# A change to a kernel

A Trainium2 kernel in raw Bass. Each change is traced through the code before it is run; then its result is given, and at the end why.

## The inputs

From the reference program:

~~~python
D_MODEL = 1024
BATCH = 1
SEQ = 512
DEPTH = 1
CHUNK = 64
EPS = 1e-6
D_CONV = D_MODEL
CONV_K = 31
SSM_EXPAND = 2
D_INNER = SSM_EXPAND * D_MODEL
SSM_HEADDIM = 64
SSM_HEADS = D_INNER // SSM_HEADDIM
SSM_GROUPS = 4
SSM_HPG = SSM_HEADS // SSM_GROUPS
SSM_STATE = 128
SSM_CONV_K = 4
N_BRANCHES = 2
IN_GLU = 2 * D_CONV
IN_Z = D_INNER
IN_XBC = D_INNER + 2 * SSM_GROUPS * SSM_STATE
IN_DT = SSM_HEADS
IN_GATE = N_BRANCHES * D_MODEL
D_IN_PROJ = IN_GLU + IN_Z + IN_XBC + IN_DT + IN_GATE
MOE_GROUPS = 8
MOE_EXPERTS_PER_GROUP = 8
N_EXPERTS = MOE_GROUPS * MOE_EXPERTS_PER_GROUP
MOE_TOP_K = 2
D_FF_EXPERT = D_MODEL // 2
MOE_BLOCK = 128
DEPTH_2 = 2
HEAD_DIM = 64
SB_HEADS = 8
SB_WIDTH = SB_HEADS * HEAD_DIM
NSA_HEADS = 8
NSA_KV_HEADS = 2
NSA_GROUP = NSA_HEADS // NSA_KV_HEADS
NSA_WIDTH = NSA_HEADS * HEAD_DIM
NSA_KV_WIDTH = NSA_KV_HEADS * HEAD_DIM
NSA_BRANCHES = 3
CMP_LEN = 32
CMP_STRIDE = 16
CMP_HIDDEN = 256
SEL_BLOCK = 64
SEL_TOP_N = 8
WINDOW = 512
def setup_inputs(seed=0):
    out = dict(first_inputs(seed))
    for name, value in second_inputs(seed + 1).items():
        if name != "x":
            out[name + "_2"] = value
    return out
def setup_inputs(seed=0):
    import zlib
    import numpy as np
    out = dict(_drawn_inputs(seed))
    spreads = {}
    factors = {'b_ada': 2.82,
     'norm1_g': 8.0,
     'cv_dw_b': 8.0,
     'cv_ln_g': 8.0,
     'cv_ln_b': 8.0,
     'ssm_conv_b': 8.0,
     'd_skip': 16.03,
     'ssm_norm_g': 8.0,
     'norm2_g': 6.066,
     'b_grp': 8.0,
     'b_er': 8.0,
     'norm_g_2': 5.763,
     'q_norm_g_2': 8.0,
     'k_norm_g_2': 8.0,
     'cmp_pe_2': 3.986,
     'cmp_b1_2': 8.0}
    for name, (base, spread) in spreads.items():
        noise = np.random.default_rng([zlib.crc32(name.encode()), seed]).standard_normal(out[name].shape)
        drawn = base * np.exp(spread * noise) if base else spread * noise
        out[name] = jnp.asarray(drawn.astype(out[name].dtype))
    for name, factor in factors.items():
        out[name] = (out[name] * factor).astype(out[name].dtype)
    return out
~~~

## The kernel

This version passes the check below. Parts that the changes do not touch are left out, as marked.

~~~python
import itertools
import math
from contextlib import ExitStack
import concourse.bass as bass
from concourse import mybir
F32 = mybir.dt.float32
I32 = mybir.dt.int32
U32 = mybir.dt.uint32
ALU = mybir.AluOpType
ACT = mybir.ActivationFunctionType
AX_X = mybir.AxisListType.X
P = 128
T = 512
NT = T // P
D = 1024
KD = D // P
EPS = 1e-6
CONV_K, SSM_K = 31, 4
D_INNER, HEADS, HD, GROUPS, STATE = 2048, 32, 64, 4, 128
KI = D_INNER // P
# ... lines 21 to 27 left out
NEXP, NGRP, EPG, FF, TOPK = 64, 8, 8, 512, 2
NASG = T * TOPK
WIN = 32
LAYERS, SBH, NH, KVH = 2, 8, 8, 2
CMP_LEN, CMP_STRIDE, CMP_HID = 32, 16, 256
NCMP = (T - CMP_LEN) // CMP_STRIDE + 1
SCALE = HD ** -0.5
OFF = {0: 512, 2: 896, 1: 1024}
OFFW = {i: P * (NT - 1 - i) for i in OFF}
PACK = 1280
# ... lines 38 to 51 stand in the diff
    _n = 0
    for _kind, _count in _kinds:
        AFTER[_kind] = _n
# ... lines 55 to 62 left out
def build(nc, a, out):
    ctx = ExitStack()
    with ctx:
        sems = {}
        def S(name):
            if name not in sems:
                sems[name] = ctx.enter_context(nc.semaphore(name))
            return sems[name]
        def sb(name, cols, dt=F32):
            return ctx.enter_context(nc.sbuf_tensor(name, [P, cols], dt))
        PS = ctx.enter_context(nc.psum_tensor("PS", [P, 8, 512], F32))
# ... lines 74 to 76 left out
        xT_ = sb("xT", KD * T)
        nT_ = sb("nT", KD * T)
        S0 = sb("S0", 8192)
        S1 = sb("S1", 8448)
        TAIL = sb("TAIL", 10752)
        SQ_ = sb("SQ", 2 * T)
        RSTD = sb("RSTD", T)
        COL = sb("COL", 512)
# ... lines 85 to 91 stand in the diff
        above = sb("above", P)
        ntri = sb("ntri", P)
        nones = sb("nones", P)
        bd64 = sb("bd64", P)
        fold = sb("fold", WIN)
        DT_, AD_, LS = sb("DT", P), sb("AD", P), sb("LS", 2 * P)
        DTB, ALG = sb("DTB", HEADS), sb("ALG", HEADS)
        DSK = sb("DSK", KI)
        WDT_ = sb("WDT", KD * HEADS)
        def v3(ap, n):
            return ap.rearrange("p (a b) -> p a b", b=n)
        xT, nT, SQ = v3(xT_[:, :], T), v3(nT_[:, :], T), v3(SQ_[:, :], T)
# ... lines 104 to 113 left out
        XS = v3(S0[:, :], T)
        XD = v3(S1[:, 0:8192], D_INNER)
        BC = v3(S2, T)
# ... lines 117 to 134 left out
        SPARE = sb("SPARE", 3)
# ... lines 136 to 233 left out
        YG = v3(S0[:, :], D)
# ... lines 235 to 249 left out
        def table(eng, row, e, lo, hi):
            return eng.value_load(TAB[0:1, bass.ds(NEXP * row + e, 1)], min_val=lo, max_val=hi)
        def window(start, i):
            return bass.ds(nc.s_assert_within(start + WIN * i, 0, NASG, skip_runtime_bounds_check_because="its rows are its expert's"), WIN)
        ROW_START, ROW_NWIN, ROW_BEFORE, ROW_END = range(4)
        MAXW = NEXP + NASG // WIN
        def sp_moe(sp):
            def load(b, j, e):
                w = [a["w1"], a["w3"], a["w2"]][j][0]
                src = w[bass.ds(e, 1)].rearrange("o (p k) n -> (o p) (k n)", p=P)
                dst = expert_slot(b, j)
                sem = S(f"slab{(NSLAB1 + RING_AT[j]) % NSLOT}_landed") if b == 0 else S(f"odd{j}_landed")
                sp.dma_start(dst, src).then_inc(sem, 16)
            for n, j in enumerate((2, 0, 1)):
                _, sem, value = slabs[NSLAB1 - NSLOT + n]
                sp.wait_ge(S(sem), value)
                load(0, j, 0)
            sp.wait_ge(S("scattered"), 16 * 8)
            sp.wait_ge(S("vector_milestone"), AFTER["tab_ready"] + 1)
            sp.wait_ge(S("vector_milestone"), AFTER["route_done"] + 1)
            load(1, 0, 1)
            load(1, 1, 1)
            sp.wait_ge(S("transposed"), AFTER["sorted_turned"] + 16)
            load(1, 2, 1)
            with sp.Fori(1, NEXP // 2) as m:
                for b in range(2):
                    e = 2 * m + b
                    end = table(sp, ROW_END, e - 2, 1, MAXW)
                    sp.wait_ge(S("h_mm"), CREDIT + end)
                    load(b, 0, e)
                    load(b, 1, e)
                    sp.wait_ge(S("y_part"), CREDIT + end)
                    load(b, 2, e)
            sp_second(sp)
        def pool_moe(pool):
# ... lines 285 to 287 left out
            pool.iota(IOI, [[1, NEXP]], base=0, channel_multiplier=0).then_inc(S("iota_ready"), 1)
# ... lines 289 to 298 left out
            with pool.Fori(0, NEXP) as e:
                start = table(pool, ROW_START, e, 0, NASG)
                nwin = table(pool, ROW_NWIN, e, 1, T // WIN)
                before = table(pool, ROW_BEFORE, e, 0, MAXW)
                with pool.Fori(0, nwin) as i:
                    w = before + i
                    pool.wait_ge(S("yo_act"), CREDIT + w + 1)
                    pool.wait_ge(S("y_stored"), 16 * w + 16)
                    pool.dma_start(y_d[window(start, i), :].rearrange("r (t c) -> t r c", c=256), YO).then_inc(S("y_stored"), 16)
            pool.wait_ge(S("vector_milestone"), AFTER["rows_complete"] + 1)
# ... lines 309 to 315 stand in the diff
            for t in range(NT):
                for k in range(KD):
                    if t == 0:
                        pe.wait_ge(S("n2_ready"), k + 1)
                    m = mm(PS[:, 0, 72 * t:72 * t + 72], nT[:, k, P * t:P * t + P], WR[:, k, :], k == 0, k == KD - 1)
            m.then_inc(S("router_product"), 1)
            for n in range(8):
# ... lines 323 to 325 left out
                else:
                    pe.wait_ge(S("rstd_root"), 7)
# ... lines 328 to 359 left out
            with pe.Fori(0, NEXP // 2) as m_:
                for b in range(2):
# ... lines 362 to 366 left out
                    with pe.Fori(0, nwin) as i:
                        w = before + i
                        pe.wait_ge(S("xw_ready"), w + 1)
                        pe.wait_ge(S("ht_ready"), CREDIT + w)
# ... lines 371 to 377 left out
                        pe.wait_ge(S("ht_ready"), CREDIT + w + 1)
                        pe.transpose(PS[:, 1, 0:P], HR, ident[:, :]).then_inc(S("ht_turned"), 1)
                        pe.wait_ge(S("hts_ready"), CREDIT + w + 1)
                        expert_landed(pe, b, 2, m_)
                        pe.wait_ge(S("yo_act"), CREDIT + w)
                        for j in range(4):
                            for t in range(4):
# ... lines 385 to 403 stand in the diff
            act.dma_start(WR[:, :, 0:NGRP], cols(a["w_grp"][0], 0, NGRP)).then_inc(S("router_landed"), 16)
            act.dma_start(WR[:, :, NGRP:72], cols(a["w_er"][0], 0, NEXP)).then_inc(S("router_landed"), 16)
            act.wait_ge(S("norm_scaled"), AFTER["n2_scaled"] + KD)
# ... lines 407 to 425 left out
                act.activation(XR[:, 0:4, P * j:P * j + P], v3(PS[:, 4, :], P), ACT.Copy).then_inc(S("xr_act"), 1)
            act.wait_ge(S("vector_milestone"), AFTER["angles_ready"] + 1)
# ... lines 428 to 433 stand in the diff
                before = table(act, ROW_BEFORE, e, 0, MAXW)
                with act.Fori(0, nwin) as i:
                    w = before + i
                    act.wait_ge(S("h_mm"), CREDIT + w + 1)
                    act.activation(HS, PS[:, 0, 0:P], ACT.Silu).then_inc(S("hs_ready"), 1)
# ... lines 439 to 448 stand in the diff
            dve.wait_ge(S("router_landed"), 32)
            link(dve.tensor_copy(IOF, IOI))
# ... lines 451 to 474 left out
            dve.wait_ge(S("scalar_milestone"), AFTER["gexp"] + NT)
            dve.wait_ge(S("scalar_milestone"), AFTER["eexp"] + 1)
# ... lines 477 to 484 left out
            dve.tensor_reduce(NWC[0:NEXP, :], CMPT[0:NEXP, :], AX_X, ALU.add).then_inc(S("vector_milestone"), 1)
# ... lines 486 to 496 left out
            dve.memset(SPARE[:, 2:3], 0.0).then_inc(S("vector_milestone"), 1)
# ... lines 498 to 503 left out
            with dve.Fori(0, NEXP // 2) as m_:
                for b in range(2):
# ... lines 506 to 509 left out
                    with dve.Fori(0, nwin) as i:
                        w = before + i
                        dve.wait_ge(S("h_mm"), CREDIT + w)
# ... lines 513 to 515 left out
                        dve.tensor_tensor(HR, HS, PS[:, 0, P:2 * P], ALU.mult).then_inc(S("ht_ready"), 1)
                        dve.wait_ge(S("ht_turned"), w + 1)
                        dve.tensor_copy(HT, v3(PS[:, 1, 0:P], WIN)).then_inc(S("hts_ready"), 1)
            total = table(dve, ROW_END, NEXP - 1, 1, MAXW)
# ... lines 520 to 539 stand in the diff
        SQL, RTL, PJL, MGL = 15, 8, 31, 32
        W_KC, W_KW, W_NZ = 4 * 512 + 512, 4 * 512 + 512 + 512, 3352
        SBQ, SBK = v3(S0[:, 0:2048], T), v3(S0[:, 2048:4096], T)
        SBV, YA = v3(S0[:, 4096:6144], 512), v3(S0[:, 6144:8192], T)
        NQ, YB = v3(S1[:, 0:2048], T), v3(S1[:, 2048:4096], T)
        KSD, KWD = v3(S1[:, 4096:5120], T), v3(S1[:, 5120:6144], T)
        VS, VW = v3(S1[:, 6144:6656], P), v3(S1[:, 6656:7168], P)
        NA = T + NCMP
        COS, COSC = S1[:, 7168:7168 + T], S1[:, 7168 + T:7168 + NA]
        SIN, SINC = S1[:, 7712:7712 + T], S1[:, 7712 + T:7712 + NA]
        RP = S1[:, 8256:8384]
# ... lines 551 to 556 stand in the diff
        KC2 = TAIL[:, 6400:8448].rearrange("p (y g t) -> p y g t", y=2, g=KVH)
        XB_ = TAIL[:, 8448:8448 + 2 * 16 * 64].rearrange("p (y l n) -> p y l n", y=2, l=16)
        HTOK = TAIL[:, 4608:4864]
        HID = TAIL[:, 6144:6144 + 248].rearrange("p (y h n) -> p y h n", y=2, h=2)
        KCR, KCD = TAIL[:, 10432:10494], v3(TAIL[:, 10496:10624], 64)
        VC = v3(TAIL[0:64, 10624:10752], HD)
        PT_ = TAIL[:, 0:2048].rearrange("p (u b s) -> p u b s", u=2, b=2)
# ... lines 564 to 572 left out
        MXS = v3(TAIL[:, 2320:2324], 2)
        RS = v3(TAIL[:, 2324:2332], 2)
# ... lines 575 to 579 left out
        RK, RTM, PANG = TAIL[:, 8960:9504], TAIL[:, 9504:10048], TAIL[:, 10048:10592]
        PCOL = TAIL[:, 10592:10593]
        PS2 = PSF
        def slot2(j):
            return slot(SLAB2 + j)
        def landed2(eng, L, j):
            i = SLAB2 + j
            eng.wait_ge(S(f"slab{i % NSLOT}_landed"), 16 * (i // NSLOT + 1) + 96 * L)
        def sp_second(sp):
# ... lines 589 to 606 left out
            per = {"pj": PJL, "hid": 3, "mg": MGL, "xo": KD}
            for L in range(LAYERS):
                steps = plan(L)
                for j, (src, n, _, _) in enumerate(steps):
                    if j >= NSLOT:
                        _, _, sem, value = steps[j - NSLOT]
# ... lines 613 to 619 stand in the diff
                sp.wait_ge(S("out_rows"), 2 * t + 2)
                sp.dma_start(out[0].rearrange("(t p) d -> p t d", p=P)[:, t, :], OUTB[:, t, :]).then_inc(S("stored"), 16)
            sp.wait_ge(S("stored"), 16 * NT)
# ... lines 623 to 630 left out
        UNITS = 32
        def unit(u):
# ... lines 633 to 638 stand in the diff
                pool.wait_ge(S("const_set"), 15 + L)
                pool.affine_select(out=FUTURE[:, 384:512], in_=FUTURE[:, 384:512], compare_op=ALU.is_ge, fill=1e30, base=0,
# ... lines 641 to 646 left out
                        pool.tensor_scalar(PB[:, u % 4, b, 0:n], PB[:, u % 4, b, 0:n], RS[:, u % 4, b:b + 1],
                                           GT[:, t, g0:g0 + 1], ALU.mult, ALU.mult).then_inc(S("ps_ready"), 1)
# ... lines 649 to 658 stand in the diff
                        for k in range(KD):
                            m = mm(PS[:, j % 4, n * i:n * i + n], nT[:, k, P * t:P * t + P], w[:, k, c:c + n],
# ... lines 661 to 667 left out
                def head_squares(q):
                    pe.wait_ge(S("square_ready"), SQB + SQL * L + KD + q + 1)
                    mm(PS[:, 4, :], bd64[:, :], SQ[:, q % 2, :], True, True).then_inc(S("square_used"), 1)
# ... lines 671 to 685 left out
                def compressed_keys():
# ... lines 687 to 691 left out
                    m.then_inc(S("cmp_product"), 1)
                def compressed_values():
# ... lines 694 to 699 left out
                    m.then_inc(S("cmp_product"), 1)
                def compressed_squares():
                    pe.wait_ge(S("square_ready"), SQB + SQL * L + 15)
                    mm(PS[:, 4, 0:62], bd64[:, :], SQ[:, 0, 0:62], True, True).then_inc(S("square_used"), 1)
                def between(j):
# ... lines 705 to 714 left out
                        compressed_values()
                    if j == 15:
# ... lines 717 to 722 stand in the diff
                    if j >= 4:
# ... lines 724 to 733 stand in the diff
                        m = tokens(j, s, c, P, range(NT))
                    else:
                        m = tokens(j, s, P, P + 24, (c, c + 1))
                    m.then_inc(S("pj"), 1)
                    between(j)
                def z_scores(h):
# ... lines 740 to 743 left out
                    elif h == 0:
                        pe.wait_ge(S("pj_evac"), PJL * L + PJL)
# ... lines 746 to 754 left out
                def z_sums(h):
# ... lines 756 to 767 left out
                    m.then_inc(S("sums"), 1)
# ... lines 769 to 877 left out
                for n in range(KD):
                    if n % 4 == 0:
                        landed2(pe, L, 16 + n // 4)
                        w = v3(slot2(16 + n // 4), 512)
                    if n >= 2:
                        pe.wait_ge(S("xo_ready"), KD + KD * L + n - 1)
                    for k in range(KD):
                        if n == 0:
# ... lines 886 to 891 stand in the diff
                if n >= 4:
                    pe.wait_ge(S("out_rows"), n - 3)
                for k in range(4):
# ... lines 895 to 901 stand in the diff
                    q = sq[0]
                    act.wait_ge(S("square_used"), SQB + SQL * L + (q - 1 if q >= 1 else 0))
# ... lines 904 to 913 stand in the diff
                for y in range(2):
# ... lines 915 to 924 stand in the diff
                    j[0] += 1
                def head_square(q):
                    act.wait_ge(S("pj_evac"), PJL * L + j[0])
# ... lines 928 to 931 left out
                def hidden_silu():
                    act.wait_ge(S("hid"), 3 * L + 3)
                    for y in range(2):
                        for hc in range(2):
                            act.activation(HID[:, y, hc, :], PS[:, 7, P * hc + 64 * y:P * hc + 64 * y + 62], ACT.Silu,
                                           bias=LP[:, 44 + 2 * y + hc:45 + 2 * y + hc]).then_inc(S("hid_ready"), 1)
                def values_gates(t):
                    act.wait_ge(S("pj"), PJL * L + j[0] + 1)
                    src = v3(PS[:, j[0] % 4, 0:2 * (P + 24)], P + 24)
# ... lines 941 to 947 stand in the diff
                    if c:
                        lroot(4, HD)
                    head_square(c)
                for y in range(2):
                    act.wait_ge(S("pj"), PJL * L + j[0] + 1)
                    for g in range(KVH):
                        src = PS[64 * g:64 * g + 64, j[0] % 4, :]
                        act.activation(KC2[0:64, y, g, :], src, ACT.Copy).then_inc(S("kc2"), 1)
                        act.activation(KC2[64:P, y, g, 0:T - 1], src[:, 1:T], ACT.Copy) \
                            .then_inc(S("pj_evac") if g else S("kc2"), 1)
# ... lines 958 to 968 left out
                act.wait_ge(S("cmp_product"), 2 * L + 1)
# ... lines 970 to 972 left out
                act.wait_ge(S("cmp_product"), 2 * L + 2)
# ... lines 974 to 989 left out
                def soft(h):
# ... lines 991 to 993 left out
                    if h >= 2:
                        act.wait_ge(S("sums"), SBH * L + h - 1)
                    act.activation(G, PS2[:, b:b + PACK], ACT.Abs).then_inc(S("soft"), 1)
                    act.wait_ge(S("soft"), 2 * (SBH * L + h) + 1)
                    act.activation(G, G, ACT.Exp, scale=-1.0).then_inc(S("soft"), 1)
                    act.wait_ge(S("soft"), 2 * (SBH * L + h) + 2)
                    act.activation(G, G, ACT.Ln, bias=1.0).then_inc(S("soft_ready"), 1)
                def weights(h):
                    b = 1536 * (h % 2)
                    act.wait_ge(S("sums"), SBH * L + h + 1)
# ... lines 1004 to 1019 left out
                def cmp_exp(c):
                    act.wait_ge(S("sc_shift"), 4 * L + c + 1)
                    act.activation(SC3, SC3, ACT.Exp, scale=-1.0).then_inc(S("sc_exp"), 1)
                act.wait_ge(S("ya_ready"), 4 * L + 4)
                cmp_exp(0)
                for u in range(UNITS + 3):
                    if u >= 3:
                        pt_copy(u - 3)
                    if u < UNITS:
# ... lines 1029 to 1031 left out
                        for b in range(2):
                            act.wait_ge(S("max_ready"), 2 * (UNITS * L + u) + b + 1)
                            act.activation(PB[:, u % 4, b, 0:n], PS[:, 2 * (u % 2) + b, 0:n], ACT.Exp,
                                           bias=MXS[:, u % 2, b:b + 1], scale=-1.0, accum_out=RS[:, u % 4, b:b + 1]) \
# ... lines 1036 to 1038 left out
                for br in range(2):
                    for n in range(KD):
                        jj = 16 * br + n
                        act.wait_ge(S("mg"), MGL * L + jj + 1)
                        if br:
                            act.wait_ge(S("merged"), CREDIT + 2 * KD * L + n + 1)
# ... lines 1045 to 1047 left out
                    for n in range(KD):
                        jj = 16 * br + 8 + n
                        act.wait_ge(S("mg"), MGL * L + jj + 1)
# ... lines 1051 to 1061 stand in the diff
            link2(dve.tensor_reduce(RK[:, 0:32], v3(PF, CMP_STRIDE), AX_X, ALU.add))
            link2(dve.tensor_tensor(RTM[:, 0:NCMP], RK[:, 0:NCMP], RK[:, 1:NCMP + 1], ALU.add))
            link2(dve.tensor_scalar(RTM[:, 0:NCMP], RTM[:, 0:NCMP], 1.0 / CMP_LEN, PCOL[:, 0:1], ALU.mult, ALU.mult))
            link2(dve.tensor_copy(PANG[:, T:NA], RTM[:, 0:NCMP]))
            magic = 1.5 * 2.0 ** 23
            k_, r_ = RK[:, 0:NA], RTM[:, 0:NA]
            link2(dve.tensor_scalar(k_, PANG[:, 0:NA], 1.0 / (2 * math.pi), magic, ALU.mult, ALU.add))
# ... lines 1069 to 1072 left out
            src = PANG[:, 0:NA]
            for c in (c1, c2, c3):
                link2(dve.scalar_tensor_tensor(out=r_, in0=k_, scalar=-c, in1=src, op0=ALU.mult, op1=ALU.add))
                src = r_
            lim = 3.1415925
            link2(dve.tensor_scalar(PANG[:, 0:NA], r_, lim, -lim, ALU.min, ALU.max))
            link2(dve.tensor_scalar(r_, r_, math.pi / 2, None, ALU.add))
            link2(dve.tensor_scalar(k_, r_, math.pi, -2 * math.pi, ALU.is_gt, ALU.mult))
            link2(dve.tensor_tensor(r_, r_, k_, ALU.add))
            link2(dve.tensor_scalar(r_, r_, lim, -lim, ALU.min, ALU.max))
            for b in range(2):
                hi = slice(64 * b + 32, 64 * b + 64)
# ... lines 1085 to 1091 stand in the diff
                chain.base = LAYER_STEPS * L
                ln = chain.link
                norms = [0]
                def lrstd(cols_=T):
                    norms[0] += 1
# ... lines 1097 to 1114 stand in the diff
                        ln(dve.tensor_tensor(tmp[to], src[of], sin[of], ALU.mult))
                    ln(dve.tensor_tensor(src, src, cos, ALU.mult))
                def blocks():
                    dve.wait_ge(S("pj_evac"), PJL * L + 10)
                    ln(dve.memset(XB_[:, :, :, 2 * NCMP:64], 0.0))
# ... lines 1120 to 1132 left out
                for q in range(6):
                    if q == 4:
                        blocks()
                    src_ = NQ[:, q, :] if q < 4 else KRAW[:, q - 4, :]
# ... lines 1137 to 1140 left out
                    dve.memset(SPARE[:, 0:1], 0.0).then_inc(S("rstd_used"), 1)
# ... lines 1142 to 1153 left out
                dve.memset(SPARE[:, 0:1], 0.0).then_inc(S("rstd_used"), 1)
# ... lines 1155 to 1171 left out
                def diag(h):
                    b = 1536 * (h % 2)
                    dve.wait_ge(S("sums"), SBH * L + h + 1)
# ... lines 1175 to 1265 left out
                    dve.tensor_tensor(xT[:, n, :], xT[:, n, :], PS[:, 4 + n % 2, :], ALU.add).then_inc(S("xo_ready"), 1)
# ... lines 1267 to 1305 left out
            pool.sem_inc(S("xo_ready"), KD)
# ... lines 1307 to 1390 left out
        def _(pe):
            def mm(o, l, r, start, stop):
                return pe.matmul(o, l, r, start=start, stop=stop)
            stat = [0]
            def stats(bank, n, lhs=ones, first=True, last=True):
                for k in range(n):
                    pe.wait_ge(S("square_ready"), stat[0] + 1)
                    mm(PS[:, bank, :], lhs[:, :], SQ[:, stat[0] % 2, :], first and k == 0, last and k == n - 1) \
                        .then_inc(S("square_used"), 1)
                    stat[0] += 1
# ... lines 1401 to 1543 left out
            pe.wait_ge(S("scalar_milestone"), AFTER["cums_copied"] + 2)
# ... lines 1545 to 1564 left out
            def group_sum(g):
                pe.wait_ge(S("zsq_used"), 4 * g + 4)
                mm(PS[:, 3 + g % 2, :], ones[:, :], ZACC[:, g % 2, :], True, True).then_inc(S("zsum"), 1)
            pe.wait_ge(S("u_ready"), 7)
            for c in range(KI):
# ... lines 1570 to 1576 left out
                if c % 4 == 1 and c > 4:
                    if c // 4 >= 3:
                        pe.wait_ge(S("rstd_root"), 1 + c // 4 - 2)
                    group_sum(c // 4 - 1)
            pe.wait_ge(S("rstd_root"), 1 + 2)
            group_sum(3)
            pe.wait_ge(S("z_silu"), KI)
            pe.wait_ge(S("rstd_root"), 1 + 4)
            for n in range(KD):
                cb = n // 4
                if n % 4 == 0:
# ... lines 1588 to 1596 left out
                    for kh in range(2):
                        landed(pe, s + 1 + kh)
                        w = v3(slot(s + 1 + kh), 512)
                        pe.wait_ge(S("norm_scaled"), AFTER["yn_ready"] + KI)
# ... lines 1601 to 1628 left out
            mm(PS[:, 4, :], ones[:, :], VSUM, True, True).then_inc(S("mean_mm"), 1)
            cv_chunks(0, nT, range(1, 4))
            pe.wait_ge(S("vsq_used"), KD)
            mm(PS[:, 5, :], ones[:, :], ZACC[:, 0, :], True, True).then_inc(S("var_mm"), 1)
# ... lines 1633 to 1644 left out
            stats(4, KD)
            pe_moe(pe, mm, stats)
        @block.scalar
        def _(act):
            for t, r0, src in vec_rows:
                n = src.shape[0]
# ... lines 1651 to 1667 stand in the diff
            act.activation(COL[:, :], PS[:, 0, :], ACT.Copy).then_inc(S("scalar_milestone"), 1)
            act.activation(PECOL[:, :], PS[:, 7, 128:192], ACT.Copy).then_inc(S("scalar_milestone"), 1)
            act.wait_ge(S("scalar_milestone"), AFTER["cols_ready"] + 1)
            act.wait_ge(S("const_set"), 12)
            act.activation(SCP[:, :, 0], COL[:, C_C:C_C + KD], ACT.Silu).then_inc(S("scalar_milestone"), 1)
# ... lines 1673 to 1684 left out
            for k in range(KD):
                act.wait_ge(S("norm_scaled"), AFTER["n1_scaled"] + k + 1)
                act.activation(nT[:, k, :], nT[:, k, :], ACT.Identity, bias=MOD[:, k:k + 1]).then_inc(S("n1_ready"), 1)
            for c in range(KX + 1):
# ... lines 1689 to 1694 left out
                if c == 2:
# ... lines 1696 to 1699 left out
                    act.wait_ge(S("scalar_milestone"), AFTER["dt_soft"] + 1)
                    act.activation(LS[:, 0:P], LS[:, 0:P], ACT.Exp, scale=-1.0).then_inc(S("scalar_milestone"), 1)
                    act.wait_ge(S("scalar_milestone"), AFTER["dt_soft"] + 2)
                    act.activation(LS[:, 0:P], LS[:, 0:P], ACT.Ln, bias=1.0).then_inc(S("scalar_milestone"), 1)
# ... lines 1704 to 1716 left out
                if c >= 1:
                    act.wait_ge(S("xbc_conv"), c)
                    dst = XS[:, c - 1, :] if c - 1 < KI else BC[:, c - 1 - KI, :]
                    act.activation(dst, CA[:, (c - 1) % 2, :], ACT.Silu, bias=COL[:, C_SCB + c - 1:C_SCB + c]) \
                        .then_inc(S("xbc_done"), 1)
            for h in range(HEADS):
                E_ = head_tile(h)
                row_landed(act, h)
                for i in (0, 2, 1):
                    act.activation(E_[:, OFF[i]:OFF[i] + OFFW[i]], E_[:, OFF[i]:OFF[i] + OFFW[i]], ACT.Exp,
                                   bias=LS[:, P + 32 * i + h:P + 32 * i + h + 1])
# ... lines 1728 to 1736 left out
            for c in range(KI + 1):
# ... lines 1738 to 1742 left out
                if c >= 1:
# ... lines 1744 to 1746 left out
                    act.activation(ZQ[:, (c - 1) % 3, :], XS[:, c - 1, :], ACT.Square).then_inc(S("zsq_ready"), 1)
# ... lines 1748 to 1759 left out
            for k in range(KD):
# ... lines 1761 to 1767 left out
                act.activation(ZQ[:, k % 3, :], VB[:, k, :], ACT.Square).then_inc(S("vsq_ready"), 1)
# ... lines 1769 to 1771 left out
            for k in range(KD):
                act.wait_ge(S("norm_scaled"), AFTER["v_scaled"] + k + 1)
# ... lines 1774 to 1786 left out
        def _(dve):
            link = Chain(dve, S("dve_step")).link
            norms = [0]
# ... lines 1790 to 1793 left out
            def scaled(dst, src, gain, sem, used=False):
                dve.scalar_tensor_tensor(out=dst, in0=src, scalar=gain, in1=RSTD[:, :], op0=ALU.mult, op1=ALU.mult) \
                    .then_inc(S(sem), 1)
            def norm_done(sem, value):
                dve.wait_ge(S(sem), value)
                dve.memset(SPARE[:, 0:1], 0.0).then_inc(S("rstd_used"), 1)
# ... lines 1800 to 2003 left out
~~~

## The check

Each version is built for the chip and then run in the instruction-level simulator with its race detector on. The run must end, and the outputs must be finite and agree with the reference within bounds. A version can fail by a data race, a semaphore race, a deadlock, NaN or inf, wrong values, a read of memory that it has not written, or a refusal by the build. The simulator fills memory that was never written with NaN and refuses most reads of bytes that still belong to an earlier tile.

## Change 1, to the kernel above

~~~diff
--- before.py
+++ after.py
@@ -38,14 +38,15 @@
 SLAB = 4096
 CREDIT = 1
 CREDITED = ("h_mm", "ht_ready", "hts_ready", "yo_act", "y_part", "xo", "merged")
-LAYER_STEPS = 110
+LAYER_STEPS = 109
+TURN_ORDER = (0, 7, 1, 2, 3, 4, 5, 6)
 C_BADA, C_N1, C_DWB, C_LNG, C_LNB, C_N2, C_FIN, C_NG2, C_C = 0, 48, 56, 64, 72, 80, 88, 96, 112
 C_SCB, C_SNG, C_CB1, C_SCW, C_DWW = 120, 144, 160, 168, 264
 AFTER = {}
 for _kinds in (
     (("xbc_product", 24), ("glu_product", 16), ("z_product", 16), ("cvout_product", 16), ("mix_product", 8)),
     (("vec_turned", 6), ("x_turned", 8), ("xs_turned", 16), ("n2_turned", 8), ("sorted_turned", 16), ("moe_turned", 8), ("out_turned", 8)),
-    (("cols_ready", 2), ("silu_c_ready", 1), ("a_exp", 1), ("dt_soft", 3), ("cums_copied", 2), ("gexp", 4), ("eexp", 1), ("sines", 2)),
+    (("cols_ready", 2), ("silu_c_ready", 1), ("a_exp", 1), ("dt_soft", 3), ("cums_copied", 2), ("gexp", 4), ("eexp", 1), ("sines", 3)),
     (("mod_ready", 1), ("dt_sum", 1), ("ad_ready", 1), ("mod_rest", 1), ("gmax_ready", 1), ("ediff_ready", 1), ("cnt_ready", 1), ("windows_ready", 1), ("pos_ready", 1), ("tab_ready", 1), ("route_done", 1), ("angles_ready", 1), ("rows_complete", 1)),
     (("n1_scaled", 8), ("yn_ready", 16), ("v_scaled", 8), ("n2_scaled", 8), ("x2_ready", 8)),
 ):
@@ -85,7 +86,7 @@
         PECOL = sb("PECOL", 64)
         HG = sb("HG", 8)
         MOD = sb("MOD", 64)
-        EPSC = sb("EPSC", 1)
+        EPSC = sb("EPSC", 2)
         ident, ones = sb("ident", P), sb("ones", P)
         tri = sb("tri", 512)
         below = sb("below", P)
@@ -309,7 +310,7 @@
             for n in (0, 4, 1, 5, 2, 6, 3, 7):
                 pool.indirect_dma_start(out=YG[:, n, :], out_offset=None, in_=y_d[0:NASG, :],
                                         in_offset=bass.IndirectOffsetOnAxis(ap=POS[:, n:n + 1], axis=0)) \
-                    .then_inc(S("gathered"), 16)
+                    .then_inc(S(f"gathered{n % NT}"), 16)
             pool_second(pool)
         def pe_moe(pe, mm, stats):
             pe.wait_ge(S("router_landed"), 32)
@@ -385,19 +386,15 @@
                                 m = mm(PS[WIN * t:WIN * t + WIN, 2, 0:256], HT[:, j, :], w2[:, j, 256 * t:256 * t + 256],
                                        j == 0, j == 3)
                         m.then_inc(S("y_part"), 1)
-            for k in range(KD):
-                if k == 0:
-                    pe.wait_ge(S("moe_rows"), NT)
-                if k >= 2:
-                    pe.wait_ge(S("h2_ready"), k - 1)
-                else:
-                    total = table(pe, ROW_END, NEXP - 1, 1, MAXW)
-                    pe.wait_ge(S("ht_ready"), CREDIT + total)
-                    pe.wait_ge(S("hts_ready"), CREDIT + total)
-                for t in range(NT):
-                    m = pe.transpose(PS[:, k % 2, P * t:P * t + P], YG[:, t, P * k:P * k + P], ident[:, :])
-                m.then_inc(S("transposed"), 1)
-            stats(4, KD)
+            total = table(pe, ROW_END, NEXP - 1, 1, MAXW)
+            pe.wait_ge(S("ht_ready"), CREDIT + total)
+            pe.wait_ge(S("hts_ready"), CREDIT + total)
+            for t in range(NT):
+                pe.wait_ge(S("moe_rows"), t + 1)
+                for k in TURN_ORDER:
+                    m = pe.transpose(PS[:, k, P * t:P * t + P], YG[:, t, P * k:P * k + P], ident[:, :])
+                    if t == NT - 1:
+                        m.then_inc(S("transposed"), 1)
             pe_second(pe, mm, stats)
         def act_moe(act, square, root):
             act.wait_ge(S("ssm_product"), 16)
@@ -428,6 +425,7 @@
             act.wait_ge(S("transposed"), AFTER["sorted_turned"] + 16)
             act.activation(S1[:, 7168:7168 + NA], RTM[:, 0:NA], ACT.Sin).then_inc(S("scalar_milestone"), 1)
             act.activation(S1[:, 7712:7712 + NA], PANG[:, 0:NA], ACT.Sin).then_inc(S("scalar_milestone"), 1)
+            act.activation(BOTH_SQ, FIN_SQ, ACT.Sqrt, bias=EPSC[:, 0:1]).then_inc(S("scalar_milestone"), 1)
             act.wait_ge(S("vector_milestone"), AFTER["tab_ready"] + 1)
             with act.Fori(0, NEXP) as e:
                 nwin = table(act, ROW_NWIN, e, 1, T // WIN)
@@ -439,10 +437,11 @@
                     act.wait_ge(S("y_part"), CREDIT + w + 1)
                     act.wait_ge(S("y_stored"), 16 * w + 16)
                     act.activation(YO, PS[:, 2, 0:256], ACT.Copy).then_inc(S("yo_act"), 1)
-            for k in range(KD):
-                act.wait_ge(S("h2_ready"), k + 1)
-                square(xT[:, k, :])
-            root(4, D, 1)
+            act.wait_ge(S("scalar_milestone"), AFTER["sines"] + 3)
+            for i, k in enumerate(TURN_ORDER):
+                act.wait_ge(S("h2_ready"), i + 1)
+                square(xT[:, k, :], BOTH_SQ[:, k:k + 1])
+            root(7, D, 1, bias=EPSC[:, 1:2])
             act_second(act, square, root)
         def dve_moe(dve, link, rstd, scaled, norm_done):
             dve.wait_ge(S("iota_ready"), 1)
@@ -520,20 +519,16 @@
             dve.wait_ge(S("y_part"), CREDIT + total)
             dve.wait_ge(S("y_stored"), 16 * total + 16)
             dve.memset(SPARE[:, 2:3], 0.0).then_inc(S("vector_milestone"), 1)
-            dve.wait_ge(S("gathered"), 16 * 8)
             for t in range(NT):
+                dve.wait_ge(S(f"gathered{t}"), 16 * TOPK)
                 link(dve.tensor_scalar(YG[:, t, :], YG[:, t, :], WTS[:, 0, t:t + 1], None, ALU.mult))
                 dve.scalar_tensor_tensor(out=YG[:, t, :], in0=YG[:, NT + t, :], scalar=WTS[:, 1, t:t + 1],
                                          in1=YG[:, t, :], op0=ALU.mult, op1=ALU.add).then_inc(S("moe_rows"), 1)
-            for k in range(KD):
-                dve.wait_ge(S("transposed"), AFTER["moe_turned"] + k + 1)
-                dve.scalar_tensor_tensor(out=xT[:, k, :], in0=PS[:, k % 2, :], scalar=MOD[:, 40 + k:41 + k],
+            for i, k in enumerate(TURN_ORDER):
+                dve.wait_ge(S("transposed"), AFTER["moe_turned"] + i + 1)
+                dve.scalar_tensor_tensor(out=xT[:, k, :], in0=PS[:, k, :], scalar=MOD[:, 40 + k:41 + k],
                                          in1=xT[:, k, :], op0=ALU.mult, op1=ALU.add).then_inc(S("h2_ready"), 1)
             rstd()
-            dve.wait_ge(S("h2_ready"), KD)
-            for k in range(KD):
-                scaled(xT[:, k, :], xT[:, k, :], COL[:, C_FIN + k:C_FIN + k + 1], "norm_scaled")
-            norm_done("norm_scaled", AFTER["x2_ready"] + KD)
             dve_second(dve, link, rstd, scaled, norm_done)
         SLAB2 = NSLAB1 + 3 * (NEXP // 2)
         SQB, RTB = 24, 8
@@ -551,6 +546,14 @@
         GT = v3(DT_[:, 0:96], 24)
         W2C = LS[:, :].rearrange("p (y h d) -> p y h d", y=2, h=2)
         LP = AD_
+        FIN_SQ, BOTH_SQ, BOTH = LP[:, 48:56], LP[:, 56:64], LP[:, 64:72]
+        FIN_RSTD = TAIL[:, 0:512]
+        def entry_order(L):
+            return TURN_ORDER if L == 0 else tuple(range(KD))
+        def entry_gain(L, k):
+            return BOTH[:, k:k + 1] if L == 0 else COL[:, C_NG2 + KD * L + k:C_NG2 + KD * L + k + 1]
+        def entry_square(L, i):
+            return (SQB - KD if L == 0 else SQB + SQL * L) + i + 1
         WB, GB = v3(TAIL[:, 0:2560], PACK), v3(TAIL[:, 2560:5120], PACK)
         KRAW = v3(TAIL[:, 5120:6144], T)
         RTMP = TAIL[:, 4096:4608]
@@ -613,7 +616,9 @@
                         sp.wait_ge(S(sem), (CREDIT if sem == "xo" else 0) + per[sem] * L + value)
                     else:
                         sp.wait_ge(S("xo"), CREDIT + KD * L)
-                        sp.wait_ge(S("gathered"), 16 * 8)
+                        if L == 0 and j == 0:
+                            last_ring = table(sp, ROW_END, NEXP - 2, 1, MAXW)
+                            sp.wait_ge(S("y_part"), CREDIT + last_ring)
                     i = SLAB2 + j
                     sp.dma_start(v3(slot2(j)[:, 0:src.shape[1] * n], n), src).then_inc(S(f"slab{i % NSLOT}_landed"), 16)
             for t in range(NT):
@@ -633,6 +638,12 @@
             return u // 8, u % 8 // 2, u % 2, P * (u % 8 // 2 + 1)
         def pool_second(pool):
             for L in range(LAYERS):
+                for i, k in enumerate(entry_order(L)):
+                    if L == 0:
+                        pool.wait_ge(S("h2_ready"), i + 1)
+                    else:
+                        pool.wait_ge(S("xo_ready"), KD * L + i + 1)
+                    pool.tensor_scalar(nT[:, k, :], xT[:, k, :], entry_gain(L, k), None, ALU.mult).then_inc(S("n_ready"), 1)
                 pool.wait_ge(S("kcd_ready"), L + 1)
                 pool.wait_ge(S("vc_ready"), L + 1)
                 pool.memset(FUTURE, 0.0).then_inc(S("const_set"), 1)
@@ -649,10 +660,26 @@
         def pe_second(pe, mm, stats):
             def acc(o, l, r, start, stop=False):
                 return pe.matmul(o, l, r, start=start, stop=stop, skip_group_check=True)
+            def entry_stat(L, i):
+                pe.wait_ge(S("square_ready"), entry_square(L, i))
+                mm(PS[:, 7, :], ones[:, :], SQ[:, i % 2, :], i == 0, i == KD - 1).then_inc(S("square_used"), 1)
             for L in range(LAYERS):
-                for k in range(KD):
-                    pe.wait_ge(S("square_ready"), SQB + SQL * L + k + 1)
-                    mm(PS[:, 7, :], ones[:, :], SQ[:, k % 2, :], k == 0, k == KD - 1).then_inc(S("square_used"), 1)
+                landed2(pe, L, 0)
+                w = v3(slot2(0), 512)
+                for i, k in enumerate(entry_order(L)):
+                    pe.wait_ge(S("n_ready"), 2 * KD * L + i + 1)
+                    m = mm(PS[:, 0, :], w[:, k, 0:P], nT[:, k, :], i == 0, i == KD - 1)
+                    if i == KD - 1:
+                        m.then_inc(S("pj"), 1)
+                    if L == 0 and i >= 1:
+                        entry_stat(L, i - 1)
+                entry_stat(L, KD - 1)
+                for i, k in enumerate(entry_order(L)):
+                    m = mm(PS[:, 1, :], w[:, k, P:2 * P], nT[:, k, :], i == 0, i == KD - 1)
+                    m.then_inc(S("n_used") if i < KD - 1 else S("pj"), 1)
+                    if L == 0:
+                        pe.wait_ge(S("square_ready"), SQB + i + 1)
+                        mm(PS[:, 5, :], ones[:, :], SQ[:, i % 2, :], i == 0, i == KD - 1).then_inc(S("square_used"), 1)
                 def tokens(j, sl, c, n, tiles):
                     w = v3(slot2(sl)[:, 0:KD * 280] if sl == 5 else slot2(sl), 280 if sl == 5 else 512)
                     for i, t in enumerate(tiles):
@@ -717,6 +744,8 @@
                         compressed_squares()
                 at = -1
                 for j, (kind, s, c) in enumerate(items):
+                    if j < 2:
+                        continue
                     if s != at:
                         landed2(pe, L, s)
                         at = s
@@ -724,10 +753,10 @@
                         pe.wait_ge(S("pj_evac"), PJL * L + j - 3)
                     if kind in ("c", "c6"):
                         w = v3(slot2(s)[:, 0:KD * 280], 280) if kind == "c6" else v3(slot2(s), 512)
-                        for k in range(KD):
-                            if j == 0:
-                                pe.wait_ge(S("n_ready"), KD * L + k + 1)
-                            m = mm(PS[:, j % 4, :], w[:, k, c:c + P], nT[:, k, :], k == 0, k == KD - 1)
+                        for i, k in enumerate(entry_order(L)):
+                            if j == 2:
+                                pe.wait_ge(S("n_ready"), 2 * KD * L + KD + i + 1)
+                            m = mm(PS[:, j % 4, :], w[:, k, c:c + P], nT[:, k, :], i == 0, i == KD - 1)
                     elif kind == "t":
                         m = tokens(j, s, 0, 512, [c])
                     elif kind == "v":
@@ -886,6 +915,8 @@
                             pe.wait_ge(S("merged"), CREDIT + 2 * KD * L + KD + k + 1)
                         m = mm(PS[:, 4 + n % 2, :], w[:, k, P * (n % 4):P * (n % 4) + P], MG[:, k, :], k == 0, k == KD - 1)
                     m.then_inc(S("xo"), 1)
+                    if n and L + 1 < LAYERS:
+                        entry_stat(L + 1, n - 1)
             pe.wait_ge(S("xo_ready"), KD + KD * LAYERS)
             for n in range(8):
                 t, half = n // 2, n % 2
@@ -895,7 +926,6 @@
                     m = pe.transpose(PS[:, n % 4, P * k:P * k + P], xT[:, 4 * half + k, P * t:P * t + P], ident[:, :])
                 m.then_inc(S("transposed"), 1)
         def act_second(act, square, root):
-            act.wait_ge(S("norm_scaled"), AFTER["x2_ready"] + KD)
             for L in range(LAYERS):
                 sq = [0]
                 def lsquare(dst_n, src):
@@ -904,10 +934,10 @@
                     act.activation(SQ[:, (q if q < KD else q - KD) % 2, 0:dst_n], src, ACT.Square).then_inc(S("square_ready"), 1)
                     sq[0] += 1
                 roots = [0]
-                def lroot(bank, n, cols_=T):
+                def lroot(bank, n, cols_=T, dst=RSTD):
                     act.wait_ge(S("square_used"), SQB + SQL * L + sq[0])
                     act.wait_ge(S("rstd_used"), RTB + RTL * L + roots[0])
-                    act.activation(RSTD[:, 0:cols_], PS[:, bank, 0:cols_], ACT.Sqrt, bias=EPSC[:, 0:1], scale=1.0 / n) \
+                    act.activation(dst[:, 0:cols_], PS[:, bank, 0:cols_], ACT.Sqrt, bias=EPSC[:, 0:1], scale=1.0 / n) \
                         .then_inc(S("rstd_root"), 1)
                     roots[0] += 1
                 act.wait_ge(S("xo"), CREDIT + KD * L)
@@ -915,10 +945,15 @@
                     act.dma_start(W2C[:, y], a["cmp_w2_2"][bass.ds(L, 1), y].rearrange("o (h p) d -> (o p) h d", p=P)) \
                         .then_inc(S("w2c_landed"), 16)
                 for k in range(KD):
-                    act.wait_ge(S("xo_ready"), KD * L + k + 1)
+                    if L:
+                        act.wait_ge(S("xo_ready"), KD * L + k + 1)
                     lsquare(T, xT[:, k, :])
-                lroot(7, D)
-                j = [0]
+                if L:
+                    lroot(7, D)
+                else:
+                    lroot(5, D, dst=FIN_RSTD)
+                j = [2]
+                act.wait_ge(S("pj_evac"), PJL * L + 2)
                 def evac(dst, func=ACT.Copy, scale=1.0):
                     act.wait_ge(S("pj"), PJL * L + j[0] + 1)
                     act.activation(dst, PS[:, j[0] % 4, 0:512], func, scale=scale).then_inc(S("pj_evac"), 1)
@@ -941,7 +976,7 @@
                     act.activation(VW[:, t:t + 2, :], src[:, :, 0:P], ACT.Copy)
                     act.activation(GT[:, t:t + 2, :], src[:, :, P:P + 24], ACT.Sigmoid).then_inc(S("pj_evac"), 1)
                     j[0] += 1
-                for c in range(4):
+                for c in range(2, 4):
                     evac(SBQ[:, c, :], scale=SCALE)
                 for c in range(4):
                     evac(NQ[:, c, :])
@@ -1051,11 +1086,14 @@
                         act.wait_ge(S("merged"), CREDIT + 2 * KD * L + KD * br + (n - 1 if n >= 2 else 0))
                         act.activation(SG[:, n % 2, :], PS[:, jj % 4, :], ACT.Sigmoid).then_inc(S("mg_evac"), 1)
         def dve_tables(dve):
-            step = [0]
+            dve.memset(EPSC[:, 1:2], EPS * EPS).then_inc(S("table_step"), 1)
+            step = [1]
             def link2(ins):
                 ins.then_inc(S("table_step"), 1)
                 step[0] += 1
                 dve.wait_ge(S("table_step"), step[0])
+            link2(dve.tensor_tensor(FIN_SQ, COL[:, C_FIN:C_FIN + KD], COL[:, C_FIN:C_FIN + KD], ALU.mult))
+            link2(dve.tensor_tensor(BOTH, COL[:, C_FIN:C_FIN + KD], COL[:, C_NG2:C_NG2 + KD], ALU.mult))
             dve.wait_ge(S("pos_landed"), 80)
             link2(dve.tensor_copy(PF, POSI))
             link2(dve.tensor_scalar(PANG[:, 0:T], PF, PCOL[:, 0:1], None, ALU.mult))
@@ -1085,7 +1123,7 @@
                 link2(dve.tensor_scalar(PANG[hi, 0:NA], PANG[hi, 0:NA], -1.0, None, ALU.mult))
             dve.memset(SPARE[:, 1:2], 0.0).then_inc(S("vector_milestone"), 1)
         def dve_second(dve, link, rstd, scaled, norm_done):
-            dve.wait_ge(S("scalar_milestone"), AFTER["sines"] + 2)
+            dve.wait_ge(S("scalar_milestone"), AFTER["sines"] + 3)
             dve.wait_ge(S("mask_ready"), 2)
             for L in range(LAYERS):
                 chain = Chain(dve, S("layer_step"))
@@ -1097,18 +1135,37 @@
                     dve.wait_ge(S("rstd_root"), RTB + RTL * L + norms[0])
                     ln(dve.reciprocal(RSTD[:, 0:cols_], RSTD[:, 0:cols_]))
                 dve.wait_ge(S("xo"), CREDIT + KD * L)
-                for dst, src_ in ((LP[:, 0:8], COL[:, bass.ds(C_NG2 + KD * L, KD)]),
-                                  (LP[:, 9:12], HG[:, bass.ds(2 + 3 * L, 3)]),
+                for dst, src_ in ((LP[:, 9:12], HG[:, bass.ds(2 + 3 * L, 3)]),
                                   (LP[:, 12:44], PECOL[:, bass.ds(32 * L, 32)]),
                                   (LP[:, 44:48], COL[:, bass.ds(C_CB1 + 4 * L, 4)])):
                     ln(dve.tensor_copy(dst, src_))
                 ln(dve.tensor_scalar(LP[:, 8:9], HG[:, bass.ds(L, 1)], -SCALE, None, ALU.mult))
-                lrstd()
-                dve.wait_ge(S("xo_ready"), KD * L + KD)
-                for k in range(KD):
-                    scaled(nT[:, k, :], xT[:, k, :], LP[:, k:k + 1], "n_ready")
-                dve.wait_ge(S("n_ready"), KD * L + KD)
+                if L:
+                    lrstd()
+                def first_queries(c):
+                    dve.wait_ge(S("pj"), PJL * L + c + 1)
+                    dve.scalar_tensor_tensor(out=SBQ[:, c, :], in0=PS[:, c, :], scalar=SCALE, in1=RSTD[:, :],
+                                             op0=ALU.mult, op1=ALU.mult).then_inc(S("pj_evac"), 1)
+                first_queries(0)
+                for i, k in enumerate(entry_order(L)):
+                    if i < KD - 1:
+                        dve.wait_ge(S("n_used"), (KD - 1) * L + i + 1)
+                    else:
+                        dve.wait_ge(S("pj"), PJL * L + 2)
+                    dve.tensor_tensor(nT[:, k, :], nT[:, k, :], RSTD[:, :], ALU.mult).then_inc(S("n_ready"), 1)
+                first_queries(1)
+                dve.wait_ge(S("n_ready"), 2 * KD * L + 2 * KD)
+                dve.wait_ge(S("pj_evac"), PJL * L + 2)
                 dve.memset(SPARE[:, 0:1], 0.0).then_inc(S("rstd_used"), 1)
+                if L == 0:
+                    norms[0] += 1
+                    dve.wait_ge(S("rstd_root"), RTB + 1)
+                    ln(dve.reciprocal(FIN_RSTD, FIN_RSTD))
+                    for k in range(KD):
+                        dve.scalar_tensor_tensor(out=xT[:, k, :], in0=xT[:, k, :], scalar=COL[:, C_FIN + k:C_FIN + k + 1],
+                                                 in1=FIN_RSTD, op0=ALU.mult, op1=ALU.mult).then_inc(S("norm_scaled"), 1)
+                    dve.wait_ge(S("norm_scaled"), AFTER["x2_ready"] + KD)
+                    dve.memset(SPARE[:, 0:1], 0.0).then_inc(S("rstd_used"), 1)
                 def rotate(src, cos, sin, tmp):
                     for q in range(4):
                         to, of = slice(32 * q, 32 * q + 32), slice(32 * (q ^ 1), 32 * (q ^ 1) + 32)
@@ -1651,17 +1708,17 @@
                 act.dma_start(VEC[r0:r0 + n, t, :], src).then_inc(S("vec_landed"), 16)
             act.dma_start(X0, a["x"][0].rearrange("(t p) d -> p t d", p=P)).then_inc(S("x_landed"), 16)
             sq = [0]
-            def square(src):
+            def square(src, scale=1.0):
                 if sq[0] >= 2:
                     act.wait_ge(S("square_used"), sq[0] - 1)
-                act.activation(SQ[:, sq[0] % 2, :], src, ACT.Square).then_inc(S("square_ready"), 1)
+                act.activation(SQ[:, sq[0] % 2, :], src, ACT.Square, scale=scale).then_inc(S("square_ready"), 1)
                 sq[0] += 1
             roots = [0]
-            def root(bank, n, count, sums="square_used"):
+            def root(bank, n, count, sums="square_used", bias=EPSC[:, 0:1]):
                 act.wait_ge(S(sums), sq[0] if sums == "square_used" else count)
                 if roots[0]:
                     act.wait_ge(S("rstd_used"), roots[0])
-                act.activation(RSTD[:, :], PS[:, bank, :], ACT.Sqrt, bias=EPSC[:, 0:1], scale=1.0 / n) \
+                act.activation(RSTD[:, :], PS[:, bank, :], ACT.Sqrt, bias=bias, scale=1.0 / n) \
                     .then_inc(S("rstd_root"), 1)
                 roots[0] += 1
             act.wait_ge(S("transposed"), AFTER["vec_turned"] + 6)
~~~

### Trace

1. The hunks in order.
 - Constants: `LAYER_STEPS` 110 to 109, new `TURN_ORDER`, "sines" 2 to 3.
 - `EPSC` grows to two columns.
 - The `gathered` semaphore becomes `gathered0..3`.
 - `pe_moe` turns into eight banks, t outside and k inside; `stats(4, KD)` goes.
 - `act_moe` gains a Sqrt into `BOTH_SQ`, scaled squares, and a root from bank 7.
 - `dve_moe` waits per t, reads bank k, and no longer scales xT.
 - New names in `LP` columns 48 to 71, and `FIN_RSTD` in TAIL.
 - SP waits on `y_part` instead of `gathered`.
 - Pool writes `nT` (`n_ready`).
 - `pe_second` gets `entry_stat`, product groups 0 and 1 on raw nT (banks 0, 1, 5, 7), and skips j < 2.
 - The xo loop gains `entry_stat(L + 1, n - 1)`.
 - `act_second` drops the x2 wait, lets `lroot` take a dst, and starts at `j = [2]`.
 - `dve_tables` adds a memset and two products.
 - `dve_second` scales queries and nT, then xT at L = 0.
 - `square` and `root` take a scale and a bias.

2. Is the algebra right? Two norms in a row give 1/sqrt(mean(x²g²) + eps·(mean(x²) + eps)), that is 1/sqrt(mean(x²(g² + eps)) + eps²). `BOTH_SQ` is sqrt(g² + eps), and the root's bias is `EPSC[:, 1:2]` = EPS·EPS. nT is x·BOTH·RSTD. This agrees.

3. `LP` columns: 0:8 is vacated, 8, 9:12, 12:44 and 44:48 stay, and 48:72 is new, within 128. `dve_tables` writes FIN_SQ and BOTH with `link2` before `angles_ready`. The Sqrt on ACT follows the `angles_ready` wait and increments to sines + 3, on which both ACT and DVE wait. `table_step` starts with one unwaited memset and `step = [1]`, so the first link waits for 2. Counts agree.

4. Gathers: n and n + 4 share `gathered{t}`, two DMAs of 16, and DVE waits for 16·TOPK = 32. Only the full count is used, so neither DMA can stand in for the other. Any other waiter on the old name would be in lines left out.

5. Turns: can PE overwrite a bank still being read? Before the first turn it waits `ht_ready`, `hts_ready` and `moe_rows` 1. The last follows the gathers, which follow `rows_complete`, set after `y_stored` 16·total + 16, so YO's read of bank 2 is over. Transposes overwrite disjoint columns. At t = 3 the increments come in TURN_ORDER, and DVE reads bank k after moe_turned + i + 1. PE then writes bank 0 after `n_ready` 1, which follows `h2_ready` 1; it writes bank 7 after `n_ready` 2, which follows `h2_ready` 2, the read of bank 7. Banks 1 and 5 come after `n_ready` 8. Closed.

6. Layer 0 squares: ACT has made 16; the next eight are 17 to 24, and `entry_square(0, i)` = 24 − 8 + i + 1 = 17 to 24. Parity `SQ[:, i % 2]` agrees. `lsquare` q = 0 waits `square_used` 24, which `entry_stat(0, 7)` supplies before group 1. Group 1 then consumes 25 to 32. No cycle: ACT makes these squares before `lroot(5)`, which alone needs `rstd_used` 8.

7. RSTD counts: `root(7)` is root 8 and waits `rstd_used` 7. DVE's first memset at L = 0 gives 8, `lroot(5)` gives root 9 (RTB + 1), and the second memset gives 9. xT is rescaled only after root 9, so ACT's reads of raw xT are finished, and pool's are finished by `n_ready` 16. Links per layer: one copy fewer, one reciprocal in either branch, so 109.

8. nT in place: DVE waits `n_used` 1 to 7 and then `pj` 2 before each write; MATMULs run in order per the Trainium skill's TensorE page, so group 0 has read every slice. `n_ready` per layer is 8 + 8, used as 2·KD·L. `pj_evac` 1 and 2 now come from DVE, and ACT waits for 2 before its own. Closed.

9. SP: the last even expert is 62, whose end is `ROW_END` row of NEXP − 2. Waiting `y_part` at CREDIT + that count covers the ring slots' readers, the form the expert loop uses for e − 2. Expert 63 waits on odd semaphores. Closed on the printed lines.

10. Layer 1 squares: `entry_stat(L + 1, n - 1)` stands inside `for n in range(KD)`, after `m.then_inc(S("xo"), 1)`. At L = 0 nothing happens for n = 0 beyond xo. At n = 1, PE waits `square_ready` ≥ `entry_square(1, 0)` = 24 + 15 + 0 + 1 = 40. Layer 0 produces 15 squares, so the count stands at 39 until ACT makes the first square of layer 1. Which waits come before it on ACT?

11. At the head of each layer ACT executes `act.wait_ge(S("xo"), CREDIT + KD * L)`, kept by the change, ahead of the W2C DMAs and of `lsquare(T, xT[:, k, :])`. At L = 1 this is xo ≥ 1 + 8 = 9. The credit is 1 and PE increments once per n. When PE blocks at n = 1, xo has had increments for n = 0 and n = 1: value 3. The other six belong to n = 2 to 7, which PE's in-order stream puts behind the wait for 40. ACT cannot pass 9, and PE cannot pass 40.

12. Can anything else open the cycle? `xo_ready` does reach 8 + 1 early through DVE's addition, so the per-slice wait `KD * L + k + 1` would let ACT square slice 0, but the xo wait stands in front of it on the same queue. Printed increments of `square_ready` for layers are ACT's `lsquare`; the 15 per layer (SQL) are accounted for, and `compressed_squares` waits for the fifteenth, 39, much earlier. Pool's layer 1 products and DVE's layer 1 start, which also waits xo ≥ 9, increment neither semaphore. Before the change the layer 1 statistics ran after the whole xo loop, so xo reached 9 first.

13. Weighing: layer 0, the rewritten MoE tail and the bank hand-offs trace through without a fault. The wait cycle between PE (`square_ready` 40, at n = 1 of layer 0's output product) and ACT (xo 9) is met on every schedule. The forecast is a hang at the end of layer 0, with PE, ACT, DVE and SP waiting.

Verdict before the run: it deadlocks (chance of passing: 4 in 100).

### Result

The version deadlocked.

~~~text
DeadlockException: Deadlock detected!
simulate(): machine quiescent with 56 timeline(s) still parked — deadlock:
  core 0 I-10907: parked on SemWait { wait: SyncWait { sync_type: semaphore, id: 128, ant_name: Some("xo"), wait_mode: sem_ge_imm, wait_value: Some(4), wait_reg: None }, receive_overhead_ns: 7 }
  core 0 I-316: parked on SemWait { wait: SyncWait { sync_type: semaphore, id: 128, ant_name: Some("xo"), wait_mode: sem_ge_imm, wait_value: Some(9), wait_reg: None }, receive_overhead_ns: 0 }
  core 0 I-4751: parked on SemWait { wait: SyncWait { sync_type: semaphore, id: 172, ant_name: Some("square_ready"), wait_mode: sem_ge_imm, wait_value: Some(40), wait_reg: None }, receive_overhead_ns: 29 }
[cut]
~~~

## Trying a fix

Steps 10 and 11 found this. The `square_ready` wait for 40 is PE's at n = 1; ACT's head-of-layer `xo` wait is for 9. The `xo` wait for 4 fits the addition of n = 2, since `xo` stands at 3. ACT must square before waiting for 9; the message is cut.

~~~diff
--- before.py
+++ after.py
@@ -941,12 +941,12 @@
                         .then_inc(S("rstd_root"), 1)
                     roots[0] += 1
+                for k in range(KD):
+                    if L:
+                        act.wait_ge(S("xo_ready"), KD * L + k + 1)
+                    lsquare(T, xT[:, k, :])
                 act.wait_ge(S("xo"), CREDIT + KD * L)
                 for y in range(2):
                     act.dma_start(W2C[:, y], a["cmp_w2_2"][bass.ds(L, 1), y].rearrange("o (h p) d -> (o p) h d", p=P)) \
                         .then_inc(S("w2c_landed"), 16)
-                for k in range(KD):
-                    if L:
-                        act.wait_ge(S("xo_ready"), KD * L + k + 1)
-                    lsquare(T, xT[:, k, :])
                 if L:
                     lroot(7, D)
~~~

Square k of layer 1 needs only `xo_ready` 9 + k and `square_used`, both supplied before PE waits for that square, so PE reaches `xo` 9. The W2C loads keep their wait and counts do not move. `xo_ready` 9 already follows every merge, which likely frees SQ and bank 7. The main risk is a fault in layer 1 that the hang hid, such as the pool's early writes of nT if a left-out name shares those bytes. Chance of passing: 77 in 100.

The patched version passed the check.

The pass confirms that squaring ahead of the `xo` wait ends the cycle, and shows no race behind it; the patched version was not run on a chip. It cures the fault and keeps the squares inside the output product, but the W2C loads now queue behind eight squares.

"ACT must square before waiting for 9" is too strong: statistics after PE's loop would also do, without the overlap. "both supplied before PE waits" is false in time: at n = 1 PE has no `xo_ready` wait, and at a later n its wait covers only slice n - 2. What holds is that the addition and the square need only PE work that stands ahead of that wait in PE's order. That SQ and bank 7 are free was said as likely, on left-out lines.

## Why change 1 failed

An in-order queue runs into a hang when a wait that it can meet only after a later increment stands in front of the work which that increment needs. In the older kernel the ACT wait did no harm, because PE did the layer-1 statistics only after its loop had raised `xo` to 9.

A chip would hang too: unsatisfiable semaphore waits are a cause that the Trainium skill's page on debugging hangs lists.

The trace in hindsight. The forecast was right, by the true cause. Steps 10 and 11 decided it, and step 12 closed the escape by `xo_ready`. The count of 15 squares a layer rested partly on left-out lines; the message's 40 fits it. Step 9's table rows and step 4's other waiters also rested on left-out lines. The pass of the patched version settles in the simulator the doubts about steps 5 to 9, since the patch moves only ACT's squares ahead of its `xo` wait.

To carry over. When statistics for the next layer move into a loop that raises a semaphore, follow the engine that feeds them back to the start of its layer. Check that no wait ahead of the feeding work asks for a count that the loop raises only after it has waited for that work.
